# A change to a kernel

A Trainium2 kernel in raw Bass for eight cores. Each change is traced through the code before it is run; then its result is given, and at the end why.

## The inputs

From the reference program:

~~~python
D_MODEL = 1024
BATCH = 2
SEQ = 16384
DEPTH = 4
DEC_BATCH = 8
DEC_SEQ = 32
PAST_LEN = 4096
CHUNK = 64
D_MIX = D_MODEL
D_A = D_MIX // 2
N_A_HEADS = 4
A_HEAD_DIM = D_A // N_A_HEADS
GMLP_CHUNK = 128
D_B = D_MIX // 4
POOL_WINDOWS = (2, 4, 8, 16)
N_POOL_GROUPS = len(POOL_WINDOWS)
POOL_GROUP = D_B // N_POOL_GROUPS
POOL_HIST = max(POOL_WINDOWS) - 1
D_C = D_MIX - D_A - D_B
CONV_W = 3
CONV_HIST = CONV_W - 1
D_IN = 2 * D_A + D_B + 3 * D_C
D_FF = 11 * D_MODEL // 4
EPS = 1e-6
kernel_name = 'hybrid_stream_gmlp_pool_shortconv'
def setup_inputs(seed: int = 0) -> dict:
    key = jax.random.key(seed)
    ks = jax.random.split(key, 24)
    f32 = jnp.float32
    nrm = lambda k, s, sc: jax.random.normal(k, s, f32) * sc
    return {
        'x_prompt': nrm(ks[0], (BATCH, SEQ, D_MODEL), 1.0),
        'x_sample': nrm(ks[1], (DEC_BATCH, DEC_SEQ, D_MODEL), 1.0),
        'state_pool': nrm(ks[2], (DEPTH, DEC_BATCH, POOL_HIST, D_B), 1.0),
        'state_conv': nrm(ks[3], (DEPTH, DEC_BATCH, CONV_HIST, D_C), 1.0),
        'state_ffn_conv': nrm(ks[4], (DEPTH, DEC_BATCH, CONV_HIST, 2 * D_FF), 1.0),
        'norm1_g': 1.0 + nrm(ks[5], (DEPTH, D_MODEL), 0.02),
        'w_in': nrm(ks[6], (DEPTH, D_MODEL, D_IN), D_MODEL ** -0.5),
        'w_s': nrm(ks[7], (DEPTH, N_A_HEADS, GMLP_CHUNK, GMLP_CHUNK), 0.5 * GMLP_CHUNK ** -0.5),
        'b_s': 1.0 + nrm(ks[8], (DEPTH, N_A_HEADS, GMLP_CHUNK), 0.1),
        'w_pool': nrm(ks[9], (DEPTH, N_POOL_GROUPS, POOL_GROUP, POOL_GROUP), POOL_GROUP ** -0.5),
        'pool_scale': 1.0 + nrm(ks[10], (DEPTH, D_B), 0.1),
        'w_conv': nrm(ks[11], (DEPTH, CONV_W, D_C), CONV_W ** -0.5),
        'w_out': nrm(ks[12], (DEPTH, D_MIX, D_MODEL), D_MIX ** -0.5),
        'norm2_g': 1.0 + nrm(ks[13], (DEPTH, D_MODEL), 0.02),
        'w_up': nrm(ks[14], (DEPTH, D_MODEL, 2 * D_FF), D_MODEL ** -0.5),
        'w_fconv': nrm(ks[15], (DEPTH, CONV_W, 2 * D_FF), CONV_W ** -0.5),
        'b_fconv': nrm(ks[16], (DEPTH, 2 * D_FF), 0.02),
        'w_down': nrm(ks[17], (DEPTH, D_FF, D_MODEL), D_FF ** -0.5),
        'final_g': 1.0 + nrm(ks[18], (D_MODEL,), 0.02),
    }
~~~

## The kernel

This version passes the check below. Parts that the changes do not touch are left out, as marked.

~~~python
import numpy as np
import concourse.bass as bass
import concourse.mybir as mybir
from contextlib import ExitStack
# ... lines 5 to 10 stand in the diff
KC = 8
DEPTH = 4
DFF = 2816
NJ = 22
NCH = 44
EPS = 1e-6
SAMP = 32
MAIN = 4096
SHIFT = 18
HALO = 384
GAP = 2
PX = 14
NTOK = HALO + MAIN + SHIFT
NOUT = MAIN + SHIFT
TAIL0 = HALO + MAIN
NSLOT = 8
SLOT = KC * 256
SQW = 484
NF = 2
# ... lines 30 to 35 left out
O_PSC = O_FG + KC
# ... lines 37 to 44 left out
NCST = O_M01 + 2
class Tile:
    def __init__(self, idx, tok0, T, cut, last, out=None):
        self.idx = idx
        self.tok0 = tok0
        self.T = T
# ... lines 51 to 61 left out
        self.first = idx == 0
        self.last = last
# ... lines 64 to 67 left out
    def outs(self, l):
        return [(self.D[l], self.cut[l]), (self.cut[l], self.T)]
    def n1(self, l):
# ... lines 71 to 75 left out
def make_tiles():
    ts = [Tile(0, 0, 1024, (576, 640, 704, 704), False, out=(128, 256, 384, 384))]
# ... lines 78 to 84 stand in the diff
NBACK = 2
LEAD = NJ - NBACK
NSH = 5
DN_ORDER = [(m, gi) for gi in range(2) for m in range(2)] + [(m, gi) for m in range(2, NSH) for gi in range(2)] + \
# ... lines 89 to 95 stand in the diff
    mid = t.D[l] + half
    todo = [(j, [(a0, a1)], 0) for j in range(NFRONT)] + [(j, [(b0, b1)], 1) for j in range(NFRONT)]
    todo += [(j, [(a0, mid), (mid, b1)], 1) for j in range(NFRONT, LEAD)]
    todo += [(j, [(a0, a1)], 0) for j in range(LEAD, NJ)] + [(j, [(b0, b1)], 1) for j in range(LEAD, NJ)]
    out, at, had = [], 0, {}
    for p, (j, cols, ui) in enumerate(todo):
        if len(cols) == 2:
            at += at % 2
        fi, fh = at // 2 % NF, at % 2
        at += len(cols)
        spots = [(fi, fh + i) for i in range(len(cols))]
        before = [had[s] for s in spots if s in had]
        out.append((j, cols, ui, fi, fh, max(before) if before else None))
        for s in spots:
            had[s] = p
    return out
# ... lines 112 to 114 left out
        self.at = at
# ... lines 116 to 118 left out
class Line:
    def __init__(self, eng):
        self.eng = eng
        self.past = {}
        self.dma_start = eng.dma_start
    def wait_ge(self, sem, value):
        if self.past.get(sem.name, 0) < value:
            self.past[sem.name] = value
# ... lines 127 to 136 stand in the diff
    for _ in range(2):
        nc, counts = program(counts)
    return nc
def program(known):
    nc = bass.Bass("TRN2", target_bir_lowering=False)
    tiles = TILES
    TMAX = max(t.T for t in tiles)
    TW = max(t.T - t.base for t in tiles)
    T1 = max(t.T for t in tiles if t.idx % 2 == 1)
    NCHK = (TMAX + 127) // 128
    def din(name, shape):
        return nc.dram_tensor(name, list(shape), F32, kind="ExternalInput").ap()
    def dout(name, shape):
        return nc.dram_tensor(name, list(shape), F32, kind="ExternalOutput").ap()
# ... lines 151 to 160 left out
    sffn_d = din("sffn", [128, DEPTH * NCH, 2])
    w_in_d = din("w_in_r", [DEPTH, 6, 128, SLOT])
# ... lines 163 to 169 stand in the diff
    o_conv = dout("conv_o", [128, DEPTH, 2, 2, 2])
    o_ffn = dout("ffn_o", [128, DEPTH, NCH, 2, 2])
# ... lines 172 to 174 left out
    cst = sb("cst_t", [128, NCST], F32)
# ... lines 176 to 180 left out
    ring = sb("ring", [128, NSLOT, SLOT], BF16)
    xbuf = [sb("m_x0", [128, KC, TMAX], F32), sb("m_x1", [128, KC, T1], F32)]
# ... lines 183 to 191 left out
    fix = sb("fix", [128, DEPTH * NCH, 2], F32)
    class Carver:
# ... lines 194 to 197 left out
        def skip(self, shape, dt):
            esz = 4 if dt == F32 else 2
            self.off = (self.off + 31) // 32 * 32
            o = self.off
            self.off += int(np.prod(shape[1:])) * esz
            self.top = max(self.top, self.off)
            return (o, shape, dt)
        def view(self, spec):
            o, shape, dt = spec
            n = int(np.prod(shape[1:]))
# ... lines 208 to 214 stand in the diff
    cv = Carver()
    s_u = cv.skip([128, 4, TW], F32)
# ... lines 217 to 221 left out
    s_Q = cv.skip([128, 2, 2 + TW], F32)
    s_d = (s_Q[0], [128, 2, TW], BF16)
# ... lines 224 to 235 stand in the diff
    nq = [cv.t[:, nqo + i * SQW:nqo + (i + 1) * SQW] for i in range(6)]
# ... lines 237 to 257 left out
    ps = nc.alloc_psum_tensor("ps", [128, 8, 512], F32)
    def C(off, n=1):
        return cst[:, off:off + n]
    S = {}
    value = {}
    steps = {}
    def up(name, *step):
        value[name] = value.get(name, 0) + 1
        steps[(name,) + step] = value[name]
        return S[name], 1
    def up16(name, *step):
        value[name] = value.get(name, 0) + 16
        steps[(name,) + step] = value[name]
        return S[name], 16
# ... lines 272 to 281 stand in the diff
        if pos < P_U:
            return "pv", n, tiles[n // DEPTH].chunks(n % DEPTH)[-1][0] // 128
        if pos < P_GB:
            return "pu", n, 2 * (pos - P_U) + 1, 1
        if pos < P_OUT:
            return "pgate", n, 1, 1
        if pos < P_UP:
            return "pout", n, 1, 2 * (pos - P_OUT) + 1
# ... lines 290 to 297 stand in the diff
            return w_in_d[l, pos]
        if pos < P_U:
            return w_v_d[l, pos - P_V]
        if pos < P_OUT:
            return w_in_d[l, pos - 2]
        if pos < P_UP:
# ... lines 304 to 310 stand in the diff
    acc_at = {}
# ... lines 312 to 327 left out
        kind, n, i = nid
# ... lines 329 to 336 left out
        kind, n, i = nid
# ... lines 338 to 343 left out
    def scratch(nid, i):
        a, e_ = span(nid)
        return (nq if nid[0] == "n2" else yq)[i][:, 0:e_ - a]
    def total(nid):
        return scratch(nid, 2 if nid[0] == "n1" and nid[1] % DEPTH == 0 else nid[2])
    def dn_norm(n, gi):
# ... lines 350 to 355 stand in the diff
        nb = [0]
        def take(*step):
            b = nb[0] % 8
            nb[0] += 1
            if emptied[b] is not None:
                pe.wait_ge(*at(*emptied[b]))
            emptied[b] = step
            return b
        def ones(nid):
            n = span(nid)[1] - span(nid)[0]
            b = take("ln", *nid)
            bank_of["pn", nid] = b
            pe.wait_ge(*at("init", "ones"))
            pe.wait_ge(*at(*sum_step(nid)))
            eng.matmul(ps[:, b, 0:n], ones_b[:], accb[:, acc_at[nid], 0:n], start=True, stop=True).then_inc(*up("pn", *nid))
        def direct(nid, buf, off):
            n = span(nid)[1] - span(nid)[0]
            b = take("ln", *nid)
            bank_of["pn", nid] = b
            pe.wait_ge(*at("init", "ones"))
            pe.wait_ge(*at("dsa", *nid))
            if nid[2] == 0:
                pe.wait_ge(*at("dsv", *nid))
            for k in range(KC):
                mm = eng.matmul(ps[:, b, 0:n], ones_b[:], buf[:, k, off:off + n], start=k == 0, stop=k == KC - 1)
            mm.then_inc(*up("pn", *nid))
# ... lines 382 to 384 left out
        def mixer(t, l, n):
            T = t.T
# ... lines 387 to 521 left out
        def ffn(t, l, n):
            lag = up_lag(t, l)
            done = 0
            for p, (j, cols, ui, fi, fh, _) in enumerate(plan_of(t, l)):
# ... lines 526 to 528 left out
                for t_ in range(2):
# ... lines 530 to 532 left out
                    for i, (a, e_) in enumerate(cols):
# ... lines 534 to 544 left out
                        for k in range(KC):
                            if j == 0 and t_ == 0 and ui == 0 and k in (0, 4, 6):
                                pe.wait_ge(*at("h", "n2", n, 0, {0: 3, 4: 5, 6: 7}[k]))
# ... lines 548 to 561 stand in the diff
                    opened[m, gi] = take("xd", n, gi, m)
# ... lines 563 to 572 stand in the diff
            for g, (m, gi) in enumerate(DN_ORDER):
                if (m, gi) == (NSH + 1, 1):
                    ones(dn_norm(n, 0))
                if m == 0:
                    part(0, gi, 0, LEAD)
                    part(1, gi, 0, LEAD)
# ... lines 579 to 585 stand in the diff
                mixer(t, l, t.idx * DEPTH + l)
                ffn(t, l, t.idx * DEPTH + l)
        ones(("nf", len(tiles) - 1, 1))
    def scalar_program(eng):
# ... lines 590 to 604 stand in the diff
            square_at[nid, k] = si
            place = (nid[0] == "n2", si)
# ... lines 607 to 613 stand in the diff
            act.wait_ge(*at("pn", *nid))
            eng.activation(out=rstd[:, a:e_], in_=ps[:, bank_of["pn", nid], 0:e_ - a], func=AF.Ln, bias=C(O_EPS),
                           scale=1.0 / D).then_inc(*up("ln", *nid))
            act.wait_ge(*at("ln", *nid))
            eng.activation(out=rstd[:, a:e_], in_=rstd[:, a:e_], func=AF.Exp, scale=-0.5).then_inc(*up("rs", *nid))
        def direct(nid, buf, off, step):
            x = xbuf[0]
            a, e_ = span(nid)
            for k in range(0, KC, step):
                if k == 0:
                    act.wait_ge(*at(*{0: ("xa",), 2: ("xc",), 1: ("xe",)}[nid[2]]))
                if k == 4 and nid[2] == 0:
                    act.wait_ge(*at("xb"))
                sq = eng.activation(out=buf[:, k, off:off + e_ - a], in_=x[:, k, a:e_], func=AF.Square)
            sq.then_inc(*up("dsa", *nid))
        def mixer(t, l, n):
            T, F, Q0, M = t.T, t.F[l], t.Q[l], t.M[l]
# ... lines 631 to 637 stand in the diff
            eng.activation(out=P[:, :, F:F + 16], in_=phist[:, l, :, :], func=AF.Copy).then_inc(*up("hist", n, 0))
            eng.activation(out=Q[:, :, Q0:Q0 + 2], in_=qhist[:, l, :, :], func=AF.Copy).then_inc(*up("hist", n, 1))
# ... lines 640 to 642 left out
            def take_acc(gi, j):
                c0, c1 = (Q0, t.cin[l]) if gi == 0 else (t.cin[l], T)
# ... lines 645 to 730 left out
        def ffn(t, l, n):
            T = t.T
# ... lines 733 to 744 left out
            for p, (j, cols, ui, fi, fh, before) in enumerate(plan):
# ... lines 746 to 749 left out
                for t_ in range(2):
# ... lines 751 to 764 left out
                    eng.activation(out=fscr[t_][fi][:, fh:fh + np_, 0:w], in_=ps[:, b:b + np_, 2:w + 2], func=AF.Identity,
                                   bias=C(O_BF + l * NCH + c), scale=C(O_WF + (l * NCH + c) * 3 + 2)).then_inc(*up("ev", n, p, t_))
                if p:
                    gate(p - 1)
                if np_ == 2 and crossing:
# ... lines 770 to 775 stand in the diff
                act.wait_ge(*at("xd", n, gi, m))
# ... lines 777 to 784 stand in the diff
            for l in range(DEPTH):
# ... lines 786 to 788 left out
    def vector_program(eng):
        dve = Line(eng)
        def scale(nid, ka, kb):
            a, e_ = span(nid)
# ... lines 793 to 810 left out
        def finish_sum(nid):
            n = span(nid)[1] - span(nid)[0]
            pair, last = scratch(nid, square_at[nid, KC - 2]), scratch(nid, square_at[nid, KC - 1])
            dve.wait_ge(*at("sq", *nid, KC - 1))
            eng.tensor_tensor(out=pair, in0=pair, in1=last, op=ALU.add).then_inc(*up("pp", *nid))
            dve.wait_ge(*at("add", *nid, KC - 3))
            dve.wait_ge(*at("pp", *nid))
            eng.tensor_tensor(out=accb[:, acc_at[nid], 0:n], in0=total(nid), in1=pair, op=ALU.add).then_inc(*up("sumv", *nid))
# ... lines 819 to 828 left out
            eng.tensor_copy(out=bsh, in_=bsf).then_inc(*up("prep", "b0"))
            dve.wait_ge(*at("prep", "b0"))
            eng.tensor_tensor(out=bsr, in0=bsf, in1=bsh, op=ALU.subtract).then_inc(*up("prep", "b1"))
            dve.wait_ge(*at("prep", "b1"))
            eng.tensor_scalar(out=bsf, in0=bsh, scalar1=C(O_M01), scalar2=None, op0=ALU.mult).then_inc(*up("prep", "b2"))
# ... lines 834 to 840 left out
            eng.tensor_tensor(out=fix[:], in0=sffn, in1=wf[:, :, 0:1].broadcast_to([128, nn, 2]), op=ALU.mult).then_inc(*up("prep", "f0"))
            eng.tensor_tensor(out=ftmp, in0=sffn[:, :, 1:2], in1=wf[:, :, 1:2], op=ALU.mult).then_inc(*up("prep", "f1"))
            dve.wait_ge(*at("prep", "f1"))
            eng.tensor_tensor(out=fix[:, :, 0:1], in0=fix[:, :, 0:1], in1=ftmp, op=ALU.add).then_inc(*up("prep", "fix"))
# ... lines 845 to 849 left out
            def product(gi, j):
                c0, c1 = (Q0, t.cin[l]) if gi == 0 else (t.cin[l], T)
                dve.wait_ge(*at("acc", n, gi, j))
                dve.wait_ge(*at("pin", n, gi, 1, j))
                eng.tensor_tensor(out=Q[:, j, 2 + c0:2 + c1], in0=ps[:, bank_of["pin", n, gi, 1, j], 0:c1 - c0], in1=acc[:, j, c0:c1],
                                  op=ALU.mult).then_inc(*up("q", n, gi, j))
# ... lines 856 to 924 left out
        def ffn(t, l, n):
# ... lines 926 to 928 left out
            for p, (j, cols, ui, fi, fh, _) in enumerate(plan):
# ... lines 930 to 932 left out
                for t_ in range(2):
# ... lines 934 to 937 left out
                    eng.scalar_tensor_tensor(out=buf, in0=ps[:, b:b + np_, 1:w + 1], scalar=C(wo + 1), in1=buf, op0=ALU.mult,
                                             op1=ALU.add).then_inc(*up("tap", n, p, t_, 1))
# ... lines 940 to 945 stand in the diff
                    scale(dn_norm(n, 0), 0, KC)
                dve.wait_ge(*at("pdn", n, gi, m))
                eng.tensor_tensor(out=x[:, m, c0:c1], in0=ps[:, bank_of["pdn", n, gi, m], 0:c1 - c0], in1=x[:, m, c0:c1],
                                  op=ALU.add).then_inc(*up("xd", n, gi, m))
                if l == DEPTH - 1 and not t.last and g in (0, 2):
                    scale(("n1", n + 1, g // 2), 0, KC)
                if m == KC - 1:
                    finish_sum(dn_norm(n, gi))
                    if gi == 0 and t.first and l < DEPTH - 1 and t.V[l + 1] < HALO:
                        a0 = t.V[l + 1]
# ... lines 956 to 961 stand in the diff
        eng.memset(ones_b[:], 1.0).then_inc(*up("init", "ones"))
        nid = ("n1", 0, 0)
# ... lines 964 to 970 stand in the diff
        for t in tiles:
# ... lines 972 to 975 left out
        scale(("nf", len(tiles) - 1, 1), 0, KC)
# ... lines 977 to 990 stand in the diff
                pool.wait_ge(*at("sq", *nid, k))
                if k > 1:
                    pool.wait_ge(*at("add", *nid, k - 1))
                eng.tensor_tensor(out=s, in0=s, in1=scratch(nid, square_at[nid, k]), op=ALU.add).then_inc(*up("add", *nid, k))
        def mixer(t, l, n):
            F = t.F[l]
# ... lines 997 to 1019 left out
        def ffn(t, l, n):
            plan = plan_of(t, l)
            last = t.last
            crossing = [(("n1", n + 1, i), k) for i in range(2) for k in range(KC)] if l == DEPTH - 1 and not last else []
            def gate(p):
                j, cols, ui, fi, fh, _ = plan[p]
                np_, w = len(cols), cols[0][1] - cols[0][0]
                pool.wait_ge(*at("silu", n, p))
                pool.wait_ge(*at("tap", n, p, 1))
                if last and ui == 1:
                    pool.wait_ge(*at("fixed", n, p, 1))
# ... lines 1031 to 1040 stand in the diff
                    if k == KC - 1:
                        w1 = span(nid)[1] - span(nid)[0]
                        pair, end = scratch(nid, square_at[nid, KC - 2]), scratch(nid, square_at[nid, KC - 1])
                        pool.wait_ge(*at("sq", *nid, KC - 1))
                        eng.tensor_tensor(out=pair, in0=pair, in1=end, op=ALU.add).then_inc(*up("add", *nid, KC - 2))
                        pool.wait_ge(*at("add", *nid, KC - 2))
                        eng.tensor_tensor(out=accb[:, acc_at[nid], 0:w1], in0=total(nid), in1=pair, op=ALU.add).then_inc(*up("sump", *nid))
                if last and ui == 1:
                    a0 = t.T - SAMP - cols[-1][0]
                    for t_ in range(2):
                        buf = fscr[t_][fi][:, fh + np_ - 1, a0:a0 + 2]
                        pool.wait_ge(*at("prep", "fix"))
                        pool.wait_ge(*at("tap", n, p, t_))
                        eng.tensor_tensor(out=buf, in0=buf, in1=fix[:, l * NCH + t_ * NJ + j, :], op=ALU.add).then_inc(*up("fixed", n, p, t_))
# ... lines 1055 to 1067 stand in the diff
        eng.dma_start(out=wpool[:], in_=wpool_d).then_inc(*up16("wp"))
        for i in range(5, NSLOT):
            load(i)
        for t in tiles:
            org[0] = t.base
            for l in range(DEPTH):
                mixer(t, l, t.idx * DEPTH + l)
# ... lines 1075 to 1082 stand in the diff
            eng.dma_start(out=dst, in_=src).then_inc(*up16("st%d" % i, nst[0]))
            return "st%d" % i, nst[0]
        def load_x(t):
            x = xbuf[t.idx % 2]
# ... lines 1087 to 1092 stand in the diff
            c0, c1 = t.outs(DEPTH - 1)[gi]
            a, e_ = max(c0, HALO if t.first else 0), min(c1, t.nreal)
            o0 = t.tok0 + a - HALO
# ... lines 1096 to 1102 stand in the diff
        eng.dma_start(out=xbuf[0][:, 0:4, 96:ca], in_=xT[:, 0:4, 96:ca]).then_inc(*up16("xa"))
        eng.dma_start(out=cst[:], in_=cst_d).then_inc(*up16("cst"))
        eng.dma_start(out=xbuf[0][:, :, 0:96], in_=xT[:, :, 0:96]).then_inc(*up16("xc"))
        eng.dma_start(out=xbuf[0][:, :, ca:tiles[0].T], in_=xT[:, :, ca:tiles[0].T]).then_inc(*up16("xe",))
        for pos in (3, 4):
            sp.wait_ge(*at(*slot(0, pos)))
        for i_, (dst, src) in zip("abcdefgh", [
                (wsTf, wsT_d), (maskt, mask_d), (wsCf[0:LC], wsC_d), (maskC[0:LC], maskC_d), (bsf, bs2_d), (sffn, sffn_d),
                (pso[:, :, 1, :, :], spool_d), (qso[:, :, 1, :, :], sconv_d)]):
            eng.dma_start(out=dst, in_=src).then_inc(*up16("i" + i_))
        for t in tiles:
            for l in range(DEPTH):
# ... lines 1115 to 1128 stand in the diff
        eng.dma_start(out=o_pool, in_=pso[:]).then_inc(*up16("misc", 0))
        eng.dma_start(out=o_conv, in_=qso[:]).then_inc(*up16("misc", 1))
        sp.wait_ge(*at("ups", nlast, NCH - 1))
        eng.dma_start(out=o_ffn, in_=upst[:]).then_inc(*up16("misc", 2))
# ... lines 1133 to 1144 left out
        for nid in seq:
# ... lines 1146 to 1172 left out
def prep_shared(inp):
    f = lambda k: np.asarray(inp[k], np.float32)
    w_in, w_out, w_up, w_down = f("w_in"), f("w_out"), f("w_up"), f("w_down")
    sh = {}
    cols = [12, 13, 14, 15, 8, 9, 0, 1, 2, 3, 10, 11]
# ... lines 1178 to 1180 left out
    wv = w_in[:, :, 512:1024].reshape(DEPTH, 2, 4, 128, 512)
    sh["w_v_r"] = np.ascontiguousarray(wv.transpose(0, 1, 3, 2, 4)).reshape(DEPTH, 2, 128, 4 * 512)
    wo = w_out.reshape(DEPTH, KC, 128, 4, 2, 128)
    sh["w_out_r"] = np.ascontiguousarray(wo.transpose(0, 3, 2, 4, 1, 5)).reshape(DEPTH, 4, 128, SLOT)
# ... lines 1185 to 1192 stand in the diff
    mask = (k[:, None] <= k[None, :]).astype(np.float32)
    sh["mask"] = mask
# ... lines 1195 to 1212 left out
    wp = f("w_pool")
# ... lines 1214 to 1247 left out
    sh = prep_shared(inp)
    xp = np.asarray(inp["x_prompt"], np.float32)
    xs = np.asarray(inp["x_sample"], np.float32)
    sp = np.asarray(inp["state_pool"], np.float32)
# ... lines 1252 to 1298 left out
    outs = (y_prompt, y_sample, new_pool_p, new_conv_p, new_ffn_p, new_pool_s, new_conv_s, new_ffn_s, new_v_s)
    return tuple(np.ascontiguousarray(o, dtype=np.float32) for o in outs)
def kernel(**inputs):
    return run(inputs)
~~~

## The check

Each version is built for the chip and then run in the instruction-level simulator with its race detector on. The run must end, and the outputs must be finite and agree with the reference within bounds. A version can fail by a data race, a semaphore race, a deadlock, NaN or inf, wrong values, a read of memory that it has not written, or a refusal by the build. The simulator fills memory that was never written with NaN and refuses most reads of bytes that still belong to an earlier tile.

## Change 1, to the kernel above

~~~diff
--- before.py
+++ after.py
@@ -5,6 +5,7 @@
 from concourse.bass_utils import run_bass_kernel_spmd
 F32 = mybir.dt.float32
 BF16 = mybir.dt.bfloat16
+F16 = mybir.dt.float16
 ALU = mybir.AluOpType
 AF = mybir.ActivationFunctionType
 D = 1024
@@ -78,7 +79,7 @@
     for i in range(1, 4):
         ts.append(Tile(i, 1024 + 896 * (i - 1), 896, (448,) * DEPTH, False))
     t0 = 1024 + 896 * 3
-    ts.append(Tile(4, t0, NTOK - t0 + GAP + SAMP, (416,) * DEPTH, True))
+    ts.append(Tile(4, t0, NTOK - t0 + GAP + SAMP, (410,) * DEPTH, True))
     return ts
 TILES = make_tiles()
 NFRONT = 4
@@ -89,7 +90,22 @@
     [(m, gi) for gi in range(2) for m in range(NSH, KC)]
 OUT_KS = [0, 1, 2, 3, 6, 7, 4, 5]
 P_IN, P_V, P_U, P_GB, P_OUT, P_UP, P_DN = 0, 3, 5, 7, 8, 12, 34
-NPOS = 45
+NPAIR = NJ // 2
+BLK = NPAIR * 128
+A11, A12, A22, S1, S2, S3, S4, A21 = range(8)
+LEFT = {1: A11, 2: A12, 3: S4, 4: A22, 5: S1, 6: S2, 7: S3}
+DN_SEVEN = [(1, 0), (1, 1), (5, 0), (5, 1), (6, 0), (6, 1), (2, 0), (7, 0), (2, 1), (7, 1), (3, 0), (4, 0), (3, 1), (4, 1),
+            (1, 2), (1, 3), (6, 2), (6, 3), (2, 2), (7, 2), (2, 3), (7, 3), (4, 2), (4, 3), (5, 2), (5, 3), (3, 2), (3, 3)]
+def seven(n):
+    return n >= DEPTH and n % DEPTH < DEPTH - 1
+def npos(n):
+    return P_DN + (len(DN_SEVEN) if seven(n) else 2 * KC)
+FIRST = [0]
+for _n in range(5 * DEPTH):
+    FIRST.append(FIRST[-1] + npos(_n))
+WHERE = [(_n, _p) for _n in range(5 * DEPTH) for _p in range(npos(_n))]
+SUM_ORDER = {0: [0, 2, 1, 3, 4, 6, 5, 7], 1: [1, 3, 0, 2, 5, 7, 4, 6]}
+PREP = [(DEPTH // 4 + q // 7, q % 7 * 4, q // 4, q % 4) for q in range(4 * (DEPTH - 1))]
 def plan_of(t, l):
     (a0, a1), (b0, b1) = t.outs(l)
     half = (t.T - t.D[l]) // 2
@@ -127,10 +143,10 @@
             self.eng.wait_ge(sem, value)
 PE_SEMS = ["pin", "pv", "pu", "pmix", "pgate", "ppool", "pout", "pn", "pup", "pdn"]
 ACT_SEMS = ["hist", "keep", "acc", "p", "seed", "vt", "vf", "u", "qc", "saved", "yp", "sq", "ln", "rs", "ev", "ups", "silu",
-            "dsa"]
-DVE_SEMS = ["init", "dsv", "prep", "q", "conv", "dif", "ya", "yg", "xo", "xd", "pp", "sumv", "h", "tap", "fin", "flag"]
-POOL_SEMS = ["pool", "add", "sump", "hid", "fixed"]
-DMA_SEMS = ["ring%d" % i for i in range(NSLOT)] + ["cst", "wp", "xa", "xb", "xc", "xe", "xl0", "xl1", "vst", "misc"] + \
+            "dsa", "p1"]
+DVE_SEMS = ["init", "dsv", "prep", "q", "conv", "dif", "ya", "yg", "xo", "xd", "pp", "sumv", "h", "tap", "fin", "flag", "mixv", "blend", "xpart", "u2"]
+POOL_SEMS = ["pool", "add", "sump", "hid", "fixed", "mixp", "xu"]
+DMA_SEMS = ["ring%d" % i for i in range(NSLOT)] + ["fast%d" % i for i in range(NSLOT)] + ["cst", "wp", "xa", "xb", "xc", "xe", "xl0", "xl1", "vst", "misc", "raw", "put"] + \
     ["i" + c for c in "abcdefgh"] + ["st%d" % i for i in range(4)]
 def build():
     counts = {}
@@ -163,7 +179,8 @@
     w_v_d = din("w_v_r", [DEPTH, 2, 128, SLOT])
     w_out_d = din("w_out_r", [DEPTH, 4, 128, SLOT])
     w_up_d = din("w_up_r", [DEPTH, NJ, 128, SLOT])
-    w_dn_d = din("w_dn_r", [DEPTH, 11, 128, SLOT])
+    w_dn_d = din("w_dn_r", [DEPTH, KC, 2, 128, BLK])
+    seven_d = nc.dram_tensor("w_seven", [DEPTH - 1, KC // 2, 128, 7 * BLK], F16, kind="Internal").ap()
     yT_d = dout("yT", [128, KC, NOUT])
     ysT_d = dout("ysT", [128, KC, SAMP])
     o_pool = dout("pool_o", [128, DEPTH, 2, 2, 16])
@@ -208,7 +225,7 @@
             if dt == F32:
                 ap = self.t[:, o // 4:o // 4 + n]
             else:
-                ap = self.t[:].bitcast(BF16)[:, o // 2:o // 2 + n]
+                ap = self.t[:].bitcast(dt)[:, o // 2:o // 2 + n]
             if len(shape) == 3:
                 ap = ap.rearrange("p (a b) -> p a b", a=shape[1])
             return ap
@@ -224,12 +241,19 @@
     nqo = s_P[0] // 4
     assert nqo * 4 + 6 * SQW * 4 <= s_acc[0]
     cv.off = 0
-    s_hid = cv.skip([128, NJ, TW], BF16)
+    s_hid = cv.skip([128, NJ, TW], F16)
     s_f = [[cv.skip([128, 2, FW], F32) for _ in range(NF)] for _ in range(2)]
+    s_end = cv.skip([128, 3, 448], F16)
     ub = (cv.top + 63) // 64 * 64
     cv.t = sb("union", [128, ub // 4], F32)
     u_b, vt, P, A1, A2, acc, Q, d_b = [cv.view(s) for s in (s_u, s_vt, s_P, s_A1, s_A2, s_acc, s_Q, s_d)]
     hid_t = cv.view(s_hid)
+    first_sq = cv.view((s_hid[0], [128, KC, 512], BF16))
+    end_t = cv.view(s_end)
+    ring16 = ring[:].bitcast(F16)
+    sums_t = [xb[:].rearrange("p a b -> p (a b)").bitcast(F16)[:, 0:3 * (NPAIR - 1) * 448].rearrange(
+        "p (s i c) -> p s i c", s=3, i=NPAIR - 1) for xb in xbuf]
+    stage = xbuf[1][:].rearrange("p a b -> p (a b)").bitcast(F16)[:, 0:8 * BLK].rearrange("p (b c) -> p b c", b=8)
     org = [0]
     u_b, P, A1, A2, acc, Q, d_b, hid, ycat = [Cols(b_, org) for b_ in (u_b, P, A1, A2, acc, Q, d_b, hid_t, ycat_t)]
     fscr = [[cv.view(s) for s in row] for row in s_f]
@@ -272,10 +296,10 @@
     def at(name, *step):
         return S[name], known[(name,) + step] if known else 1
     def slot(n, pos):
-        i = n * NPOS + pos
-        return "ring%d" % (i % NSLOT), i
+        i = FIRST[n] + pos
+        return ("fast%d" if seven(n) and pos >= P_DN else "ring%d") % (i % NSLOT), i
     def wview(n, pos):
-        return ring[:, (n * NPOS + pos) % NSLOT, :]
+        return (ring16 if pos >= P_DN else ring)[:, (FIRST[n] + pos) % NSLOT, :]
     def freed_by(n, pos):
         if pos < P_V:
             return "pin", n, 1, pos, 1
@@ -290,8 +314,9 @@
         if pos < P_DN:
             pl = plan_of(tiles[n // DEPTH], n % DEPTH)
             return "pup", n, max(p for p, it in enumerate(pl) if it[0] == pos - P_UP), 1
-        m = next(m for m in range(KC) if m == KC - 1 or NJ * (m + 1) // 16 > pos - P_DN)
-        return "pdn", n, 1, m
+        if seven(n):
+            return ("pdn", n) + DN_SEVEN[pos - P_DN]
+        return "pdn", n, 1, (pos - P_DN) // 2
     def w_source(n, pos):
         l = n % DEPTH
         if pos < P_V:
@@ -304,7 +329,24 @@
             return w_out_d[l, pos - P_OUT]
         if pos < P_DN:
             return w_up_d[l, pos - P_UP]
-        return w_dn_d[l, pos - P_DN]
+        if seven(n):
+            c, q = DN_SEVEN[pos - P_DN]
+            return seven_d[l, q][:, LEFT[c] * BLK:(LEFT[c] + 1) * BLK]
+        return w_dn_d[l, (pos - P_DN) // 2, (pos - P_DN) % 2]
+    def w_place(n, pos):
+        return wview(n, pos)[:, 0:BLK] if pos >= P_DN else wview(n, pos)
+    def sums(t, i):
+        w = (t.T - t.D[0]) // 2
+        if i < NPAIR - 1:
+            return [sums_t[1 - t.idx % 2][:, s_, i, 0:w] for s_ in range(3)]
+        return [end_t[:, s_, 0:w] for s_ in range(3)]
+    def parts(t, i):
+        (a0, a1), (b0, b1) = t.outs(0)
+        return [hid[:, k, c0:c1] for k in (2 * i, 2 * i + 1) for c0, c1 in ((a0, a1), (b0, b1))]
+    def right(t, c, i):
+        b11, t1, b21, b22 = parts(t, i)
+        t2, t3, t4 = sums(t, i)
+        return {1: b11, 2: b21, 3: b22, 4: t4, 5: t1, 6: t2, 7: t3}[c]
     NLAY = len(tiles) * DEPTH
     bank_of = {}
     square_at = {}
@@ -350,6 +392,10 @@
         return ("n1", n + 1, gi) if n % DEPTH < DEPTH - 1 else ("nf", n // DEPTH, gi)
     def dn_cols(n, gi):
         return tiles[n // DEPTH].outs(n % DEPTH)[gi]
+    nst = [0]
+    held = {}
+    for t in tiles[:-1]:
+        held[t.idx] = [("st%d" % (2 * t.idx % 4 + gi), 2 * t.idx + gi + 1) for gi in range(2)]
     def tensor_program(eng):
         pe = Line(eng)
         emptied = [None] * 8
@@ -548,14 +594,17 @@
                             mm = eng.matmul(ps[:, b, 0:e_ - a + 2], wv[:, k, t_, :], h[:, k, a:e_ + 2], start=k == 0,
                                             stop=k == KC - 1)
                     mm.then_inc(*up("pup", n, p, t_))
-            wd = [wview(n, P_DN + c) for c in range(11)]
-            opened = {}
-            plan = plan_of(t, l)
             last_hid = {}
-            for p, (j, cols, ui, fi, fh, _) in enumerate(plan):
+            for p, (j, cols, ui, fi, fh, _) in enumerate(plan_of(t, l)):
                 last_hid[j, ui] = p
                 if len(cols) == 2:
                     last_hid[j, 0] = p
+            if seven(n):
+                down_seven(t, l, n, last_hid)
+            else:
+                down(t, l, n, last_hid)
+        def down(t, l, n, last_hid):
+            opened = {}
             def part(m, gi, ka, kb):
                 c0, c1 = dn_cols(n, gi)
                 if (m, gi) not in opened:
@@ -563,10 +612,10 @@
                     bank_of["pdn", n, gi, m] = opened[m, gi]
                 b = opened[m, gi]
                 for k in range(ka, kb):
-                    c = NJ * m + k
-                    pe.wait_ge(*at(*slot(n, P_DN + c // 16)))
+                    wv = wview(n, P_DN + 2 * m + k % 2)
+                    pe.wait_ge(*at(*slot(n, P_DN + 2 * m + k % 2)))
                     pe.wait_ge(*at("hid", n, last_hid[k, gi]))
-                    mm = eng.matmul(ps[:, b, 0:c1 - c0], wd[c // 16][:, c % 16 * 128:(c % 16 + 1) * 128], hid[:, k, c0:c1],
+                    mm = eng.matmul(ps[:, b, 0:c1 - c0], wv[:, k // 2 * 128:(k // 2 + 1) * 128], hid[:, k, c0:c1],
                                     start=k == 0, stop=k == NJ - 1)
                 if kb == NJ:
                     mm.then_inc(*up("pdn", n, gi, m))
@@ -579,7 +628,53 @@
                 part(m, gi, LEAD if m < 2 else 0, NJ)
                 if l == DEPTH - 1 and not t.last and g in (0, 2):
                     ones(("n1", n + 1, g // 2))
-        direct(("n1", 0, 0), hid_t, 0)
+        def down_seven(t, l, n, last_hid):
+            w = (t.T - t.D[l]) // 2
+            where = {}
+            def product(c, q, ia, ib):
+                if ia == 0 and c in (1, 5, 6, 7):
+                    where[c, q] = take(*{1: ("xd", n, q, 11), 5: ("xd", n, q, 12), 6: ("u2", n, q), 7: ("xd", n, q, 21)}[c])
+                elif c in (2, 3, 4):
+                    where[c, q] = where[{2: 1, 3: 5, 4: 7}[c], q]
+                b = where[c, q]
+                bank_of["pdn", n, c, q] = b
+                pe.wait_ge(*at(*slot(n, P_DN + DN_SEVEN.index((c, q)))))
+                wv = wview(n, P_DN + DN_SEVEN.index((c, q)))
+                if c == 2:
+                    pe.wait_ge(*at("p1", n, q))
+                if c == 3:
+                    pe.wait_ge(*at("xpart" if q < 2 else "xd", n, q, 22))
+                if c == 4:
+                    pe.wait_ge(*at("xd" if q < 2 else "xpart", n, q, 22))
+                for i in range(ia, ib):
+                    if c == 1:
+                        pe.wait_ge(*at("hid", n, last_hid[2 * i, 0]))
+                    elif c == 2:
+                        pe.wait_ge(*at("hid", n, last_hid[2 * i + 1, 0]))
+                    elif c == 3:
+                        pe.wait_ge(*at("hid", n, last_hid[2 * i + 1, 1]))
+                    elif c == 5:
+                        pe.wait_ge(*at("mixv" if i == NPAIR - 1 else "mixp", n, i, 1))
+                    elif c == 6:
+                        pe.wait_ge(*at("mixv", n, i, 2))
+                    elif c == 7:
+                        pe.wait_ge(*at("mixv" if i == NPAIR - 1 else "mixp", n, i, 3))
+                    else:
+                        pe.wait_ge(*at("mixv", n, i, 4))
+                    if (c, q, i) == (5, 3, 5):
+                        ones(dn_norm(n, 0))
+                    mm = eng.matmul(ps[:, b, 0:w], wv[:, i * 128:(i + 1) * 128], right(t, c, i), start=c in (1, 5, 6, 7) and i == 0,
+                                    stop=i == NPAIR - 1,
+                                    skip_group_check=c in (2, 3, 4))
+                if ib == NPAIR:
+                    mm.then_inc(*up("pdn", n, c, q))
+            for c, q in DN_SEVEN[:4]:
+                product(c, q, 0, NPAIR - 1)
+            for c, q in DN_SEVEN[:4]:
+                product(c, q, NPAIR - 1, NPAIR)
+            for c, q in DN_SEVEN[4:]:
+                product(c, q, 0, NPAIR)
+        direct(("n1", 0, 0), first_sq, 0)
         for t in tiles:
             org[0] = t.base
             for l in range(DEPTH):
@@ -590,15 +685,16 @@
         act = Line(eng)
         nsq = [0]
         emptied = {}
-        def square(nid, k):
+        def square(nid, k, m=None):
             x = xbuf[tile_of(nid).idx % 2]
             a, e_ = span(nid)
+            m = k if m is None else m
             if nid[0] == "n1" and nid[1] % DEPTH == 0:
                 act.wait_ge(*at("xl%d" % nid[2], nid[1] // DEPTH))
             if k == 0:
                 if sum_step(nid)[0] == "sump" and nid[2] == 1:
                     act.wait_ge(*at("sump", "n1", nid[1], 0))
-                eng.activation(out=total(nid), in_=x[:, k, a:e_], func=AF.Square).then_inc(*up("sq", *nid, k))
+                eng.activation(out=total(nid), in_=x[:, m, a:e_], func=AF.Square).then_inc(*up("sq", *nid, k))
                 return
             nsq[0] += 1
             si = (2 if nid[0] == "n2" else 3) + nsq[0] % 4
@@ -607,7 +703,7 @@
             if place in emptied:
                 act.wait_ge(*at(*emptied[place]))
             emptied[place] = ("add",) + nid + (k,) if k < KC - 2 else sum_step(nid)
-            eng.activation(out=scratch(nid, si), in_=x[:, k, a:e_], func=AF.Square).then_inc(*up("sq", *nid, k))
+            eng.activation(out=scratch(nid, si), in_=x[:, m, a:e_], func=AF.Square).then_inc(*up("sq", *nid, k))
         def root(nid):
             a, e_ = span(nid)
             act.wait_ge(*at("cst"))
@@ -631,7 +727,7 @@
             s0 = T - SAMP
             halves = t.halves(l)
             if n:
-                act.wait_ge(*at("pdn", n - 1, 1, KC - 1))
+                act.wait_ge(*at("pdn", n - 1, *((3, 3) if seven(n - 1) else (1, KC - 1))))
                 if not t.first:
                     act.wait_ge(*at("saved", n - DEPTH, 1))
             act.wait_ge(*at("init", "hist"))
@@ -770,6 +866,9 @@
                     square(*crossing.pop(0))
             gate(len(plan) - 1)
             eng.activation(out=dum[:], in_=C(O_EPS), func=AF.Ln)
+            if seven(n):
+                down_seven(t, l, n)
+                return
             for g, (m, gi) in enumerate(DN_ORDER):
                 if (m, gi) == (NSH + 1, 1):
                     root(dn_norm(n, 0))
@@ -777,8 +876,31 @@
                 if l == DEPTH - 1 and not t.last and g in (0, 2):
                     root(("n1", n + 1, g // 2))
                 square(dn_norm(n, gi), m)
+        def down_seven(t, l, n):
+            w = (t.T - t.D[l]) // 2
+            def first(q):
+                act.wait_ge(*at("hid", n, len(plan_of(t, l)) - 3))
+                act.wait_ge(*at("pdn", n, 1, q))
+                eng.activation(out=fscr[0][0][:, q % 2, 0:w], in_=ps[:, bank_of["pdn", n, 1, q], 0:w], func=AF.Copy).then_inc(*up("p1", n, q))
+            def summed(gi, k):
+                m = SUM_ORDER[gi][k]
+                act.wait_ge(*at("xd", n, m // 2, 10 * (m % 2 + 1) + gi + 1))
+                square(dn_norm(n, gi), k, m)
+            for q in range(2):
+                first(q)
+            for gi, k in ((0, 0), (1, 0), (0, 1), (1, 1), (1, 2), (0, 2), (1, 3), (0, 3)):
+                summed(gi, k)
+            for q in range(2, 4):
+                act.wait_ge(*at("u2", n, q - 2))
+                first(q)
+            for k in range(4, KC):
+                summed(0, k)
+            summed(1, 4)
+            root(dn_norm(n, 0))
+            for k in range(5, KC):
+                summed(1, k)
         eng.dma_start(out=xbuf[0][:, 4:8, 96:tiles[0].cin[0]], in_=xT[:, 4:8, 96:tiles[0].cin[0]]).then_inc(*up16("xb"))
-        direct(("n1", 0, 0), hid_t, 0, 2)
+        direct(("n1", 0, 0), first_sq, 0, 2)
         root(("n1", 0, 0))
         for t in tiles:
             org[0] = t.base
@@ -940,6 +1062,19 @@
                     dve.wait_ge(*at("tap", n, p, t_, 1))
                     eng.scalar_tensor_tensor(out=buf, in0=ps[:, b:b + np_, 0:w], scalar=C(wo), in1=buf, op0=ALU.mult,
                                              op1=ALU.add).then_inc(*up("tap", n, p, t_))
+                for k, (l_, p_, lw, q) in enumerate(PREP):
+                    if t.first and (l, p) == (l_, p_ + 3):
+                        blend(k)
+                if seven(n) and p >= 2 * NFRONT + 3 and p % 2 and p < len(plan) - 1:
+                    i = (p - 3 - NFRONT) // 2
+                    if i == NFRONT // 2:
+                        for i_ in range(i):
+                            mix(t, n, i_)
+                    mix(t, n, i)
+            if seven(n):
+                mix_all(t, n, NPAIR - 1, len(plan) - 1)
+                down_seven(t, l, n, x)
+                return
             for g, (m, gi) in enumerate(DN_ORDER):
                 c0, c1 = dn_cols(n, gi)
                 if (m, gi) == (NSH + 1, 1):
@@ -956,6 +1091,75 @@
                         eng.tensor_scalar(out=x[:, :, a0:HALO], in0=x[:, :, a0:HALO], scalar1=C(O_FLAG), scalar2=None,
                                           op0=ALU.mult).then_inc(*up("flag", n))
                         dve.wait_ge(*at("flag", n))
+        def mix(t, n, i):
+            b11, t1, b21, b22 = parts(t, i)
+            t2, t3, t4 = sums(t, i)
+            dve.wait_ge(*at("mixp", n, i, 1))
+            eng.tensor_tensor(out=t2, in0=b22, in1=t1, op=ALU.subtract).then_inc(*up("mixv", n, i, 2))
+            dve.wait_ge(*at("mixv", n, i, 2))
+            eng.tensor_tensor(out=t4, in0=b21, in1=t2, op=ALU.subtract).then_inc(*up("mixv", n, i, 4))
+        def mix_all(t, n, i, p):
+            b11, t1, b21, b22 = parts(t, i)
+            t2, t3, t4 = sums(t, i)
+            dve.wait_ge(*at("hid", n, p))
+            eng.tensor_tensor(out=t3, in0=b22, in1=t1, op=ALU.subtract).then_inc(*up("mixv", n, i, 3))
+            dve.wait_ge(*at("mixv", n, i, 3))
+            eng.tensor_tensor(out=t1, in0=t1, in1=b11, op=ALU.subtract).then_inc(*up("mixv", n, i, 1))
+            dve.wait_ge(*at("mixv", n, i, 1))
+            eng.tensor_tensor(out=t2, in0=b22, in1=t1, op=ALU.subtract).then_inc(*up("mixv", n, i, 2))
+            dve.wait_ge(*at("mixv", n, i, 2))
+            eng.tensor_tensor(out=t4, in0=b21, in1=t2, op=ALU.subtract).then_inc(*up("mixv", n, i, 4))
+        def down_seven(t, l, n, x):
+            w = (t.T - t.D[l]) // 2
+            def grow(q, part, c, name="xd"):
+                m, gi = 2 * q + part // 10 - 1, part % 10 - 1
+                c0, c1 = dn_cols(n, gi)
+                dve.wait_ge(*at("pdn", n, c, q))
+                if part != 11 and not (part == 22 and c == 5 and q < 2):
+                    dve.wait_ge(*at("xu", n, q, part))
+                if part == 22 and name == "xd":
+                    dve.wait_ge(*at("xpart", n, q, 22))
+                eng.tensor_tensor(out=x[:, m, c0:c1], in0=ps[:, bank_of["pdn", n, c, q], 0:w], in1=x[:, m, c0:c1],
+                                  op=ALU.add).then_inc(*up(name, n, q, part))
+            def second(q):
+                dve.wait_ge(*at("p1", n, q))
+                dve.wait_ge(*at("pdn", n, 6, q))
+                if q > 1:
+                    dve.wait_ge(*at("xu", n, q - 2, 21))
+                eng.tensor_tensor(out=fscr[0][1][:, q % 2, 0:w], in0=ps[:, bank_of["pdn", n, 6, q], 0:w], in1=fscr[0][0][:, q % 2, 0:w],
+                                  op=ALU.add).then_inc(*up("u2", n, q))
+            for q in range(2):
+                grow(q, 22, 5, "xpart")
+            for q in range(2):
+                second(q)
+            for q in range(2):
+                grow(q, 11, 2)
+                grow(q, 22, 7)
+            for q in range(2):
+                grow(q, 12, 3)
+                grow(q, 21, 4)
+            for q in range(2, 4):
+                second(q)
+            for q in range(2, 4):
+                grow(q, 11, 2)
+                grow(q, 22, 7, "xpart")
+            for q in range(2, 4):
+                grow(q, 21, 4)
+            finish_sum(dn_norm(n, 0))
+            for q in range(2, 4):
+                grow(q, 22, 5)
+            scale(dn_norm(n, 0), 0, KC)
+            for q in range(2, 4):
+                grow(q, 12, 3)
+            finish_sum(dn_norm(n, 1))
+        def blend(k):
+            dve.wait_ge(*at("raw", k))
+            eng.tensor_tensor(out=stage[:, S1], in0=stage[:, A21], in1=stage[:, A22], op=ALU.add).then_inc(*up("blend", k, 1))
+            eng.tensor_tensor(out=stage[:, S3], in0=stage[:, A11], in1=stage[:, A21], op=ALU.subtract).then_inc(*up("blend", k, 3))
+            dve.wait_ge(*at("blend", k, 1))
+            eng.tensor_tensor(out=stage[:, S2], in0=stage[:, S1], in1=stage[:, A11], op=ALU.subtract).then_inc(*up("blend", k, 2))
+            dve.wait_ge(*at("blend", k, 2))
+            eng.tensor_tensor(out=stage[:, S4], in0=stage[:, A12], in1=stage[:, S2], op=ALU.subtract).then_inc(*up("blend", k, 4))
         eng.memset(phist[:], 0.0)
         eng.memset(qhist[:], 0.0)
         eng.memset(hhist[:], 0.0).then_inc(*up("init", "hist"))
@@ -964,7 +1168,7 @@
         a, e_ = span(nid)
         for k in range(1, KC, 2):
             dve.wait_ge(*at("xa" if k < 4 else "xb"))
-            ins = eng.tensor_tensor(out=hid_t[:, k, 0:e_ - a], in0=xbuf[0][:, k, a:e_], in1=xbuf[0][:, k, a:e_], op=ALU.mult)
+            ins = eng.tensor_tensor(out=first_sq[:, k, 0:e_ - a], in0=xbuf[0][:, k, a:e_], in1=xbuf[0][:, k, a:e_], op=ALU.mult)
         ins.then_inc(*up("dsv", *nid))
         dve.wait_ge(*at("cst"))
         scale(nid, 0, KC)
@@ -977,14 +1181,16 @@
     def gpsimd_program(eng):
         pool = Line(eng)
         def load(i):
-            n, pos = i // NPOS, i % NPOS
-            if n >= NLAY:
+            if i >= len(WHERE):
+                return
+            n, pos = WHERE[i]
+            if seven(n) and pos >= P_DN:
                 return
             if i >= NSLOT:
-                pool.wait_ge(*at(*freed_by((i - NSLOT) // NPOS, (i - NSLOT) % NPOS)))
-            eng.dma_start(out=wview(n, pos), in_=w_source(n, pos)).then_inc(*up16(*slot(n, pos)))
+                pool.wait_ge(*at(*freed_by(*WHERE[i - NSLOT])))
+            eng.dma_start(out=w_place(n, pos), in_=w_source(n, pos)).then_inc(*up16(*slot(n, pos)))
         def refill(n, pos):
-            load(n * NPOS + pos + NSLOT)
+            load(FIRST[n] + pos + NSLOT)
         def add(nid, k):
             s = total(nid)
             if 1 <= k < KC - 2:
@@ -1031,10 +1237,31 @@
                 eng.tensor_tensor(out=hid[:, j, cols[0][0]:cols[-1][1]].rearrange("p (a b) -> p a b", a=np_),
                                   in0=fscr[0][fi][:, fh:fh + np_, 0:w], in1=fscr[1][fi][:, fh:fh + np_, 0:w],
                                   op=ALU.mult).then_inc(*up("hid", n, p))
+            def mix(i):
+                b11, b12, b21, b22 = parts(t, i)
+                t2, t3, t4 = sums(t, i)
+                if i == 0 and l == 0:
+                    for st in held[t.idx - 1]:
+                        pool.wait_ge(*at(*st))
+                for p_ in range(len(plan)):
+                    if plan[p_][0] in (2 * i, 2 * i + 1):
+                        pool.wait_ge(*at("hid", n, p_))
+                eng.tensor_tensor(out=t3, in0=b22, in1=b12, op=ALU.subtract).then_inc(*up("mixp", n, i, 3))
+                pool.wait_ge(*at("mixp", n, i, 3))
+                eng.tensor_tensor(out=b12, in0=b12, in1=b11, op=ALU.subtract).then_inc(*up("mixp", n, i, 1))
             for p, (j, cols, ui, fi, fh, _) in enumerate(plan):
                 np_, w = len(cols), cols[0][1] - cols[0][0]
+                for k, (l_, p_, lw, q) in enumerate(PREP):
+                    if t.first and (l, p) == (l_, p_):
+                        fetch(k, lw, q)
                 if p:
                     gate(p - 1)
+                    if seven(n):
+                        if p == 2 * NFRONT:
+                            for i in range(NFRONT // 2):
+                                mix(i)
+                        elif p > 2 * NFRONT and plan[p - 1][0] % 2 and len(plan[p - 1][1]) == 2:
+                            mix(plan[p - 1][0] // 2)
                 if np_ == 2 and crossing:
                     nid, k = crossing.pop(0)
                     add(nid, k)
@@ -1055,13 +1282,42 @@
                 if ui == 1:
                     refill(n, P_UP + j)
             gate(len(plan) - 1)
-            gone = 0
+            if seven(n):
+                x = xbuf[t.idx % 2]
+                def spread(q, part):
+                    m, gi = 2 * q + part // 10 - 1, part % 10 - 1
+                    c0, c1 = dn_cols(n, gi)
+                    pool.wait_ge(*at("u2", n, q))
+                    if part == 22 and q < 2:
+                        pool.wait_ge(*at("xpart", n, q, 22))
+                    eng.tensor_tensor(out=x[:, m, c0:c1], in0=x[:, m, c0:c1], in1=fscr[0][1][:, q % 2, 0:c1 - c0],
+                                      op=ALU.add).then_inc(*up("xu", n, q, part))
+                for q0 in (0, 2):
+                    for q, part in ((q0, 22), (q0 + 1, 22), (q0, 12), (q0, 21), (q0 + 1, 12), (q0 + 1, 21)):
+                        spread(q, part)
+                    if q0 == 0:
+                        for pos in range(12):
+                            refill(n, P_DN + pos)
+                        for gi, k in ((0, 0), (1, 0), (0, 1), (1, 1), (1, 2), (0, 2), (1, 3), (0, 3)):
+                            add(dn_norm(n, gi), k)
+                for gi, k in ((0, 4), (0, 5), (0, 6), (0, 7), (1, 4), (1, 5), (1, 6), (1, 7)):
+                    add(dn_norm(n, gi), k)
+                for pos in range(12, len(DN_SEVEN)):
+                    refill(n, P_DN + pos)
+                return
             for g, (m, gi) in enumerate(DN_ORDER):
                 if gi == 1:
-                    while gone < (NJ * (m + 1) // 16 if m < KC - 1 else 11):
-                        refill(n, P_DN + gone)
-                        gone += 1
+                    refill(n, P_DN + 2 * m)
+                    refill(n, P_DN + 2 * m + 1)
                 add(dn_norm(n, gi), m)
+        def fetch(k, lw, q):
+            if k:
+                pool.wait_ge(*at("put", k - 1))
+            else:
+                pool.wait_ge(*at("prep", "fix"))
+            for b, m, par in ((A11, 2 * q, 0), (A12, 2 * q, 1), (A21, 2 * q + 1, 0), (A22, 2 * q + 1, 1)):
+                ins = eng.dma_start(out=stage[:, b], in_=w_dn_d[lw, m, par])
+                ins.then_inc(*up16("raw", k))
         pool.wait_ge(*at("xa"))
         for i in range(5):
             load(i)
@@ -1075,8 +1331,6 @@
                 ffn(t, l, t.idx * DEPTH + l)
     def sync_program(eng):
         sp = Line(eng)
-        nst = [0]
-        held = {}
         def store(dst, src):
             i = nst[0] % 4
             nst[0] += 1
@@ -1087,6 +1341,8 @@
             for i, (c0, c1) in enumerate([(0, t.cin[0]), (t.cin[0], t.T)]):
                 for st in held.get(t.idx - 2, []):
                     sp.wait_ge(*at(*st))
+                if t.idx > 1:
+                    sp.wait_ge(*at("pdn", (t.idx - 1) * DEPTH + DEPTH - 2, 3, 3))
                 eng.dma_start(out=x[:, :, c0:c1], in_=xT[:, :, t.tok0 + c0:t.tok0 + c1]).then_inc(*up16("xl%d" % i, t.idx))
         def save_y(t, gi):
             x = xbuf[t.idx % 2]
@@ -1096,7 +1352,7 @@
             step = 2 if t.last and gi == 1 else KC
             for k in range(0, KC, step):
                 sp.wait_ge(*at("fin", "nf", t.idx, gi, k + step - 1))
-                held.setdefault(t.idx, []).append(store(yT_d[:, k:k + step, o0:o0 + e_ - a], x[:, k:k + step, a:e_]))
+                store(yT_d[:, k:k + step, o0:o0 + e_ - a], x[:, k:k + step, a:e_])
                 if t.last and gi == 1:
                     store(ysT_d[:, k:k + step, :], x[:, k:k + step, t.T - SAMP:t.T])
         ca = tiles[0].cin[0]
@@ -1115,14 +1371,24 @@
                 n = t.idx * DEPTH + l
                 if l == 0 and t.idx:
                     save_y(tiles[t.idx - 1], 1)
-                if l == 2 and not t.last:
+                if l == DEPTH - 1 and not t.last:
                     if t.first:
-                        sp.wait_ge(*at("prep", "fix"))
+                        sp.wait_ge(*at("put", len(PREP) - 1))
                     load_x(tiles[t.idx + 1])
                 if t.last:
                     sp.wait_ge(*at("vf", n))
                     eng.dma_start(out=o_v[:, l, :], in_=vf[t.T - t.chunks(l)[-1][0] - SAMP:t.T - t.chunks(l)[-1][0], :]).then_inc(
                         *up16("vst", l))
+                for k, (l_, p_, lw, q) in enumerate(PREP):
+                    if t.first and l_ == l:
+                        sp.wait_ge(*at("blend", k, 3))
+                        sp.wait_ge(*at("blend", k, 4))
+                        eng.dma_start(out=seven_d[lw, q], in_=stage[:, 0:7].rearrange("p b c -> p (b c)")).then_inc(*up16("put", k))
+                if seven(n):
+                    sp.wait_ge(*at("put", len(PREP) - 1))
+                    for pos in range(P_DN, npos(n)):
+                        sp.wait_ge(*at(*freed_by(*WHERE[FIRST[n] + pos - NSLOT])))
+                        eng.dma_start(out=w_place(n, pos), in_=w_source(n, pos)).then_inc(*up16(*slot(n, pos)))
             save_y(t, 0)
         nlast = NLAY - 1
         sp.wait_ge(*at("saved", nlast, 1))
@@ -1185,8 +1451,8 @@
     wu = w_up.reshape(DEPTH, KC, 128, 2, NJ, 128)
     sh["w_up_r"] = np.ascontiguousarray(wu.transpose(0, 4, 2, 1, 3, 5)).reshape(DEPTH, NJ, 128, KC * 256)
     wd = w_down.reshape(DEPTH, NJ, 128, 8, 128)
-    wd = wd.transpose(0, 3, 1, 2, 4).reshape(DEPTH, 11, 16, 128, 128)
-    sh["w_dn_r"] = np.ascontiguousarray(wd.transpose(0, 1, 3, 2, 4)).reshape(DEPTH, 11, 128, SLOT)
+    wd = wd.reshape(DEPTH, NJ // 2, 2, 128, KC, 128).transpose(0, 4, 2, 3, 1, 5)
+    sh["w_dn_r"] = np.ascontiguousarray(wd).reshape(DEPTH, KC, 2, 128, BLK)
     wst = np.ascontiguousarray(f("w_s").transpose(3, 0, 1, 2)).reshape(128, DEPTH * 4, 128)
     sh["wsT"] = wst
     k = np.arange(128)
~~~

### Trace

1. Hunks, in order.
- F16 is added. The last tile's cut goes 416 → 410. NPOS gives way to `npos`/`FIRST`/`WHERE`, `DN_SEVEN`, `SUM_ORDER` and `PREP`.
- Semaphores p1, mixv, blend, xpart, u2, mixp, xu, raw, put and fast0..7 are added.
- `w_dn_r` becomes [4,8,2,128,1408]; an Internal DRAM `w_seven` in F16 is new.
- hid becomes F16. `s_end`, `first_sq`, `ring16`, `sums_t` and `stage` are views of the union, ring and xbuf.
- `slot`, `wview`, `freed_by` and `w_source` are rewritten; `w_place` is new.
- PE, ACT, DVE and Pool each get a seven-product down path for n>=4, l<3. DVE and Pool mix hid, and DVE blends weights. SP loads the fast weights, stores the blends, and issues `load_x` at l=3. Host packing changes.

2. Algebra. S1=A21+A22, S2=S1-A11, S3=A11-A21, S4=A12-S2; t1=b12-b11, t2=b22-t1, t3=b22-b12, t4=b21-t2. Then C11=P1+P2, U2=P1+P6, C12=U2+P5+P3, C22=U2+P7+P5, and C21=U2+P7+P4, because t4 carries the opposite sign to the usual one. `grow` adds c=2 to 11; 3 (on 5's bank) to 12; 4 (on 7's bank) to 21; 5 and 7 to 22; Pool's `spread` adds U2 to 12, 21 and 22. `LEFT` matches. The host transpose gives [KC, parity, 128, 11, 128], which `wv[:, k // 2 * 128...]` with `k % 2` and A11..A22 (m=2q, 2q+1) agree with.

3. Space. BLK=1408; stage is 8*1408*2=22528 B in xbuf[1], which holds 8*896*4=28672. Sums take 3*10*448*2=26880 B, within both xbufs. first_sq takes 8192 B inside hid. s_end adds at most 2688 B to the union; the total cannot be formed. Last tile: T=4498-3712+34=820, half 410, equal to the new cut, so the four quadrants have equal width. The mixer lines affected by the cut are left out.

4. Weight preparation. PREP runs in tile 0, l=1 (k 0..6, p 0,4..24) and l=2 (k 7..11, p 0..16). Do the four fetch DMAs all count? `ins.then_inc(*up16("raw", k))` stands inside the loop, so `raw` for k is 64(k+1), the full sum. Fetch k waits put k-1; put waits blend 3 and 4, and 4 is last on DVE (1,3,2,4). Thus stage is reused only after it is read out. Blend k is at p_+3, at most 27 of 28 plan items. Pool's fetch at p_=4 waits a blend that DVE does after p=3's taps; those taps need only gates Pool has passed. No cycle. Stage overlays preparation data, guarded by `prep, fix`. Tile 1's load waits the last put.

5. Down weights. Positions 34..61 of a seven layer come from SP on `fast`, the others from Pool on `ring`, so no semaphore has two issuers. Position 34 waits the slot of position 26 (up j=14); 42 waits pdn (1,0). Pool's refills for positions 0..19 hit the `seven` return; 20..27 load the next layer's 0..7 after their pdn. In plain layers, m=7 (pos 14,15) takes the slots of m=3, freed by its gi=1, which precedes (7,0). SP copies F16 to F16; the casting loads are on gpsimd, where the Trainium skill's DMA page says a cast must be issued.

6. Mixing. Plan has 8+16+4=28 items. Pool at p=8 mixes i=0,1; p=10 gives i=2; p=24 gives i=9. DVE at p=11 does 0,1,2; p=25 does 9; `mix_all` does i=10 after hid 27. t1 overwrites b12, but t3 has read b12 first and is awaited (`mixp ..., 3`). No product needs b12. PE's waits name mixp for t1 and t3, mixv for t2 and t4, and mixv for i=10: each writer is covered.

7. Sums in the other xbuf. Tile 1 writes xbuf[0] while tile 0's y may be going out? `for st in held[t.idx - 1]` waits both stores; step 2*idx+gi+1 and semaphore (2*idx+gi)%4 match the store order tile0 gi0 (st0,1), tile0 gi1 (st1,2), tile1 gi0 (st2,3). The next load waits pdn(layer 2,3,3), which is PE's last product, so every read of sums precedes the load.

8. PSUM. Takes give, counted from the first: (1,0)0 (1,1)1 (5,0)2 (5,1)3 (6,0)4 (6,1)5 (7,0)6 (7,1)7; then (1,2)0 after xd 0,11; (1,3)1; (6,2)2 after xd 0,12; (6,3)3; (7,2)4 after u2 0; (7,3)5; (5,2)6 after xd 0,21; (5,3)7; `ones` 0 after xd 2,11. Does the second product collide with a reader of the first? c=2 waits p1; c=3 waits xpart 22 (q<2) or xd 22; c=4 the converse. Each is the read of that very bank. The PSUM page of the Trainium skill allows a synchronised read of a partial sum, and a matmul without `first_mm` adds where bits are set, which c=1,5,7 set at i=0.

9. Scratch. `first` writes fscr[0][0] after hid 25: the tail items 24,25 have fi=0 and 26,27 have fi=1, so that wait is exact. `second` writes fscr[0][1] after `mix_all` waited hid 27. For q=2, first waits u2 0 and second waits xu 0,21, Pool's last read for q=0. The next mixer's ACT waits pdn(3,3); that product waited xd(3,22), after DVE's grow(3,21) waited xu(3,21). So Pool's and DVE's scratch reads are behind it too.

10. Could the four streams lock? second(2) needs p1(2): ACT passes eight squares, needing xd up to (1,21), already earlier on DVE, and adds that Pool does after its first spreads. PE (4,2) needs xpart(2,22), needing xu(2,22), needing u2(2); u2(3) follows with (6,3) already issued. `ones` in (5,3) needs sumv, needing sq(0,7), needing xd(3,21), from (4,3), earlier on PE. Square (1,6) needs sumv of gi 0, issued before grow 22. `scale` needs root, which stands after summed(1,4) on xd(2,22). (3,2) needs only that xd. No cycle appears.

11. x order for part 22: q<2 is xpart, xu, xd; q>=2 is xu, xpart, xd, with matching waits. Part 12 and 21 wait xu; part 11 has no U2. SUM_ORDER at gi 0 is 0,2,1,3,4,6,5,7, each m once; adds follow the same k order in Pool, and `finish_sum` waits add 5 and sq 7.

12. F16 operands are on both sides of every down matmul, first_sq stays bf16 with ones, and DVE takes one PSUM input at a time. F16 rounding of sums of a few units is small. Left-out lines naming xd or pdn of the prior layer cannot be checked.

13. No fault was found. The riskiest access is Pool's write of sums into the other tile's xbuf, closed by the `held` waits and the pdn wait in `load_x`; next the paired products on one bank, closed by p1, xpart and xd. The forecast is a pass, with residual doubt on unseen lines.

Verdict before the run: it passes the check (chance of passing: 77 in 100).

### Result

The version passed the check. It also gave the right result on a Trainium2 chip.

## Why change 1 passed

A near version failed with a data race:

~~~text
RaceCondition: Single-core race (core 0)
WRITE(union) without proper synchronization with prior op READ(union) which is Pool instruction #569, but this WRITE is only synchronized with Pool instructions through #568.
Prior Instruction I-52361 :  PL TensorTensor out=[dt.float16@union_set+19488:[[30304, 128], [1, 448]]] in=[dt.float32@union_set+10692:[[15152, 128], [1, 448]], dt.float32@union_set+12628:[[15152, 128], [1, 448]]] op=AluOpType.mult  update:S[hid]++1
Current Instruction I-35771 : ACT Activation out=[dt.float32@union_set+10692:[[15152, 128], [1, 448]]] in=[dt.float32@ps_set+512:[[4096, 128], [1, 448]], 0, 1, 0] func=ActivationFunctionType.Copy  update:S[p1]++1
~~~

From that version to this one:

~~~diff
--- before.py
+++ after.py
@@ -880,4 +880,5 @@
             w = (t.T - t.D[l]) // 2
             def first(q):
+                act.wait_ge(*at("hid", n, len(plan_of(t, l)) - 3))
                 act.wait_ge(*at("pdn", n, 1, q))
                 eng.activation(out=fscr[0][0][:, q % 2, 0:w], in_=ps[:, bank_of["pdn", n, 1, q], 0:w], func=AF.Copy).then_inc(*up("p1", n, q))
~~~

The place where it could most easily have broken is the reuse of `fscr[0][0]` by ACT's `first(q)` while Pool's last gates may still read it. `pdn` of (1,q) proves too little. PE's c == 1 waits `last_hid[2 * i, 0]`, which for i = 10 is item 24 (j = 20). Item 25 (j = 21) also uses `fi` 0, with `fh` 1.

The line `act.wait_ge(*at("hid", n, len(plan_of(t, l)) - 3))` waits for item 25 of 28. Items 26 and 27 use `fi` 1, so nothing more is needed.

The near version lacks only that line, and its message fits. The operand stride 12628 − 10692 = 1936 is four rows of 484. Setting 10692 as row 1 puts row 0 at 10208 = 11 × 928, so 19488 = 21 × 928 is `hid` j = 21. Pool #569 is therefore item 25, and #568 is item 24. The write is q odd; likely q = 1, since q = 3 comes after `u2`, whose DVE producer follows `mix_all`'s wait on item 27.

The deciding rule fits the message: a wait on a semaphore covers Pool only through the last Pool instruction that the awaited chain reaches. No chip run of the near version is shown here.

The trace in hindsight. The forecast was right. Step 9 decided it: items 24 and 25 have `fi` 0, and the added wait names item 25, the last reader. The recount agrees: `at` is 40 and 41 there, then 42 and 43.

Step 13 ranked Pool's writes into the other tile's xbuf as riskiest; the near version broke at step 9's place instead.

Steps 2, 3 and 12 lean partly on left-out lines: the mixer, the value of `D`, the union total and waits on the previous layer. The pass settles those doubts for the simulator run, and the chip run gave the right result.

To carry over. When an engine reuses scratch that a queue of earlier items still reads, find the last item using that buffer index and check that the awaited chain reaches that item, not merely the item a product needs.
